# A change to a kernel

A Trainium2 kernel in raw Bass. Each change is traced through the code before it is run; then its result is given, and at the end why.

## The inputs

From the reference program:

~~~python
D_MODEL = 1024
BATCH = 1
SEQ = 1024
DEPTH = 1
DEC_BATCH = 1
DEC_SEQ = 64
PAST_LEN = 1024
CHUNK = 64
N_PAST_CHUNKS = 8
ATTN_REACH = N_PAST_CHUNKS * CHUNK
BAND = (N_PAST_CHUNKS + 1) * CHUNK
N_HEADS_A = 8
HEAD_DIM_A = 64
D_ATTN = N_HEADS_A * HEAD_DIM_A
REL_CLIP = 256
N_REL = 2 * REL_CLIP + 1
ATTN_SCALE = HEAD_DIM_A ** -0.5
N_HEADS_B = 4
DK_B = 128
DV_B = 128
D_RNN = N_HEADS_B * DK_B
IN_WIDTHS = (D_ATTN, D_ATTN, D_ATTN, D_RNN, D_RNN, D_RNN, D_RNN, D_MODEL, D_MODEL)
D_IN = sum(IN_WIDTHS)
IN_SPLITS = tuple(sum(IN_WIDTHS[:i + 1]) for i in range(len(IN_WIDTHS) - 1))
PEER_HEADS = 8
N_KEYS = 128
N_EXPERTS = N_KEYS * N_KEYS
PEER_HALF = 128
PEER_TOPK = 16
PEER_BLOCK = 128
EPS = 1e-6
kernel_name = 'streaming_hybrid_bandattn_hgrn2_peer'
_drawn_inputs = setup_inputs
def setup_inputs(seed: int = 0) -> dict:
    key = jax.random.key(seed)
    ks = jax.random.split(key, 20)
    def nrm(k, shape, scale):
        return jax.random.normal(k, shape, jnp.float32) * scale
    a_len = min(ATTN_REACH, PAST_LEN)
    return {
        'x_prompt': nrm(ks[0], (BATCH, SEQ, D_MODEL), 1.0),
        'x_sample': nrm(ks[1], (DEC_BATCH, DEC_SEQ, D_MODEL), 1.0),
        'cache_attn_k': nrm(ks[2], (DEPTH, DEC_BATCH, a_len, N_HEADS_A, HEAD_DIM_A), 1.0),
        'cache_attn_v': nrm(ks[3], (DEPTH, DEC_BATCH, a_len, N_HEADS_A, HEAD_DIM_A), 1.0),
        'state_hgrn': nrm(ks[4], (DEPTH, DEC_BATCH, N_HEADS_B, DK_B, DV_B), 0.5),
        'norm_mix': 1.0 + nrm(ks[5], (DEPTH, D_MODEL), 0.05),
        'w_in': nrm(ks[6], (DEPTH, D_MODEL, D_IN), D_MODEL ** -0.5),
        'rel_bias': nrm(ks[7], (DEPTH, N_HEADS_A, N_REL), 0.2),
        'lb_logits': nrm(ks[8], (DEPTH + 1, D_RNN), 0.1),
        'hgrn_norm': 1.0 + nrm(ks[9], (DEPTH, N_HEADS_B, DV_B), 0.05),
        'w_branch_a': nrm(ks[10], (DEPTH, D_ATTN, D_MODEL), D_ATTN ** -0.5),
        'w_branch_b': nrm(ks[11], (DEPTH, D_RNN, D_MODEL), D_RNN ** -0.5),
        'w_out': nrm(ks[12], (DEPTH, D_MODEL, D_MODEL), D_MODEL ** -0.5),
        'norm_ffn': 1.0 + nrm(ks[13], (DEPTH, D_MODEL), 0.05),
        'peer_query': nrm(ks[14], (DEPTH, D_MODEL, PEER_HEADS * 2 * PEER_HALF), D_MODEL ** -0.5),
        'peer_subkeys': nrm(ks[15], (DEPTH, 2, PEER_HEADS, N_KEYS, PEER_HALF), PEER_HALF ** -0.5),
        'peer_u': nrm(ks[16], (DEPTH, N_EXPERTS, D_MODEL), D_MODEL ** -0.5),
        'peer_v': nrm(ks[17], (DEPTH, N_EXPERTS, D_MODEL), PEER_HEADS ** -0.5),
        'norm_final': 1.0 + nrm(ks[18], (D_MODEL,), 0.05),
    }
def setup_inputs(seed=0):
    import zlib
    import numpy as np
    out = dict(_drawn_inputs(seed))
    spreads = {}
    factors = {'rel_bias': 3.104}
    for name, (base, spread) in spreads.items():
        noise = np.random.default_rng([zlib.crc32(name.encode()), seed]).standard_normal(out[name].shape)
        drawn = base * np.exp(spread * noise) if base else spread * noise
        out[name] = jnp.asarray(drawn.astype(out[name].dtype))
    for name, factor in factors.items():
        out[name] = (out[name] * factor).astype(out[name].dtype)
    return out
~~~

## The kernel

This version passes the check below. Parts that the changes do not touch are left out, as marked.

~~~python
from contextlib import ExitStack
import concourse.bass as bass
from concourse import mybir
F32 = mybir.dt.float32
U32 = mybir.dt.uint32
ALU = mybir.AluOpType
ACT = mybir.ActivationFunctionType
AX = mybir.AxisListType.X
P = 128
D = 1024
DK = D // P
SEQ = 1024
DEC = 64
CH = 64
# ... lines 15 to 30 left out
NL = 6
LEVELS = [32, 16, 8, 4, 2, 1]
SAMPLE = 8
GROUPS = [[(0, 128, 0)], [(1, 128, 0), (2, 128, 128)], [(3, 128, 0), (4, 128, 128)],
          [(5, 128, 0), (6, 128, 128)], [(SAMPLE, 64, 0), (7, 128, 64)]]
NG = len(GROUPS)
NT = sum(len(g) for g in GROUPS)
WG = 256
MOST = max(len(g) for g in GROUPS)
SG = [g for g in range(NG) if any(t[0] == SAMPLE for t in GROUPS[g])][0]
# ... lines 41 to 53 stand in the diff
    return PH // 2 if tid == SAMPLE else PH
TILES = [t for g in GROUPS for t in g]
HEAD = [(tn, h) for tn, t in enumerate(TILES) for h in range(heads_in(t[0]))]
FIRST = [HEAD.index((tn, 0)) for tn in range(NT)]
HEADS = len(HEAD)
# ... lines 59 to 68 stand in the diff
    nt = len(GROUPS[g])
    nh = sum(heads_in(t[0]) for t in GROUPS[g])
    a = [6.0, 2.5, 0.5, 1.5, 0.5, 3.0] + [2.0] * nt
# ... lines 72 to 78 left out
    before = [(s, x) for s, costs in zip("ABCDEFGHI", (a, b, c, d, e, f, gg, h, [4.0])) for x in costs]
# ... lines 80 to 86 left out
def units():
    out = []
    norm = {3: 0, 6: 1, 9: 2}
    for m in range(HEADS + 2):
        now = []
        for k in range(TOPK):
            for q, step in top_at(m, k):
                now.append(("T", q, step))
            now.append(("R", m, k))
# ... lines 96 to 108 left out
    for stage, _ in slices(0)[0][:slices(0)[1]]:
# ... lines 110 to 127 left out
        for q, stage, _ in todo[at:]:
# ... lines 129 to 151 left out
    rows, taken = [], {}
# ... lines 153 to 164 left out
    rows, _ = row_table()
# ... lines 166 to 186 left out
    for g, _, it in order():
# ... lines 188 to 194 left out
        for _ in left:
# ... lines 196 to 236 left out
    slot, turn, before = [], [], []
# ... lines 238 to 245 left out
def build(nc, x_prompt, x_sample, cache_k, cache_v, state_in, norm_mix, w_in, rel_bias, lb_logits,
# ... lines 247 to 251 left out
    early = sum(len(mine) for mine, _, _, first, _ in sets if products[first][0] == 0 and products[first][1] != "I")
    block_slot, block_turn, block_before = weight_slots(len(blocks), early)
    last_product = {}
    for mine, _, _, first, end in sets:
# ... lines 256 to 261 left out
    for _, _, _, first, end in sets:
        set_ends.setdefault(products[first][:2], []).append(end - 1)
    att = [(g, h, ti) for g in range(NG) for h in range(HA) for ti in range(len(GROUPS[g]))]
    att_no = {s: n for n, s in enumerate(att)}
    tile_no = {(g, ti): n for n, (g, ti) in enumerate((g, ti) for g in range(NG) for ti in range(len(GROUPS[g])))}
    norm_no = {}
    for g in range(NG):
        for s in "AH":
            for ti in range(len(GROUPS[g])):
                norm_no[g, s, ti] = len(norm_no)
    norm_batch = {(g, s): 2 * g + n for g in range(NG) for n, s in enumerate("AH")}
    top_no = {}
    for g in range(NG):
        for ti in range(len(GROUPS[g])):
            for h in range(heads_in(GROUPS[g][ti][0])):
                top_no[g, ti, h] = len(top_no)
    rows_in, taken = row_table()
# ... lines 279 to 289 stand in the diff
        def sb(name, shape, dt=F32):
            return ctx.enter_context(nc.sbuf_tensor(name, shape, dt))
        def sem(name):
            return ctx.enter_context(nc.semaphore(name))
        PS = ctx.enter_context(nc.psum_tensor("PS", [P, 8, 512], F32))
        xp_row = PS[:, 4:6, :].rearrange("p a b -> p (a b)")
        flat = PS[:, :, :].rearrange("p a b -> p (a b)")
        masks = sb("masks", [P, NL + 1, P])
        ident = masks[:, NL, :]
        sel = sb("sel", [P, DEC])
        gain_mix = sb("gain_mix", [P, DK])
        lbl = sb("lbl", [P, 2, HB])
        lb = sb("lb", [P, HB])
        one_lb = sb("one_lb", [P, HB])
        iota16 = sb("iota16", [P, TOPK])
        restart = sb("restart", [P, WG])
        xnT = sb("xnT", [P, DK, WG])
        kT = sb("kT", [P, CB, KV * P])
        v = sb("v", [P, KV, DA])
        T12 = sb("T12", [P, 2, MOST, DA])
# ... lines 310 to 312 left out
        wring = sb("wring", [P, NW, 2048])
        S_tile = sb("S_tile", [P, HB, 2, P])
        S_mid = sb("S_mid", [P, HB, P])
        ss = sb("ss", [P, 8])
        rstd = sb("rstd", [P, 8])
        idx = sb("idx", [P, LISTS * P], U32)
# ... lines 319 to 327 stand in the diff
        wk = sb("wk", [P, 2, TOPK])
        esum = sb("esum", [P, 2])
        erstd = sb("erstd", [P, 2])
        def cut(ap, *shape):
            names = "abcd"[:len(shape)]
            if len(shape) == 1:
                return ap
            return ap.rearrange(f"p ({' '.join(names)}) -> p {' '.join(names)}", **dict(zip(names, shape)))
        def part(at, *shape):
# ... lines 337 to 339 left out
            return cut(arena[:, 20 * WG + at:20 * WG + at + n], *shape)
        M = cut(arena[:, 0:8 * WG], DK, WG)
        Q = cut(arena[:, 8 * WG:12 * WG], CB, WG)
        K2 = cut(arena[:, 12 * WG:16 * WG], CB, WG)
        Q2 = cut(arena[:, 16 * WG:20 * WG], CB, WG)
        kC = cut(arena[:, 0:2048], CB, 4 * P)
        vC = cut(arena[:, 12 * WG:12 * WG + 2048], 4, DA)
        kS = part(2624, CB, DEC)
        vS = part(2880, DA)
        hx = part(2 * D, 2, D)
        xn = part(4 * D, 2, D)
        gain_ffn = part(6 * D, D)
# ... lines 352 to 359 left out
        sg = part(0, DK, WG)
        E = part(0, NL + 1, HB, P)
# ... lines 362 to 368 stand in the diff
        ob = part(6912, HB, P)
        ssq = part(7424, HB)
# ... lines 371 to 380 left out
        held = ring[:, HELD + 2:HELD + 4, :].rearrange("p a b -> p (a b)")
        def weight_block(b):
# ... lines 383 to 385 left out
            return ring[:, 2 * n - 2:2 * n, :].rearrange("p a b -> p (a b)").rearrange("p (k n) -> p k n", k=4)
        def in_held(at, *shape):
# ... lines 388 to 390 left out
            return cut(held[:, at:at + n], *shape)
        held_s1 = ring[:, HELD:HELD + 2, :].rearrange("p a b -> p (a b)").rearrange("p (h a b) -> p h a b", h=PH, a=2)
# ... lines 393 to 400 left out
        sk = cut(ring[:, 0:2, :].rearrange("p a b -> p (a b)"), 16, P)
        skTs = cut(ring[:, 2:4, :].rearrange("p a b -> p (a b)"), 16, P)
        lb_in, ss_set = sem("lb_in"), sem("ss_set")
        const_in, rel_in, sk_in, relE, rel_out, sk_tr, sk_cp, sk_out, consts, lb_d, lb_a, state_loaded = [
            sem(n) for n in ("const_in", "rel_in", "sk_in", "relE", "rel_out", "sk_tr", "sk_cp", "sk_out",
                             "consts", "lb_d", "lb_a", "state_loaded")]
        dve_chain = sem("dve_chain")
        top_chain = sem("top_chain")
        merged = sem("merged")
        w_in_sem = [sem(f"w_landed{n}") for n in range(NWE)]
        pj_ready = sem("pj_ready")
        pj_free = [sem("pj_free0"), sem("pj_free1")]
        x_in, n_sq, n_ms, n_rt, n_rs, xn_ready, tr_ready = [sem(n) for n in (
            "x_in", "n_sq", "n_ms", "n_rt", "n_rs", "xn_ready", "tr_ready")]
        tr_free = sem("tr_free")
        kc_in, vc_in, kt_tr, kt_cp, kv_out = [sem(n) for n in ("kc_in", "vc_in", "kt_tr", "kt_cp", "kv_out")]
        bias_in = [sem("bias_in0"), sem("bias_in1")]
        at_sc, at_biased, at_max, at_exp, at_pT, at_ptc, at_pv, at_rinv, at_oa = [sem(n) for n in (
            "at_sc", "at_biased", "at_max", "at_exp", "at_pT", "at_ptc", "at_pv", "at_rinv", "at_oa")]
        oT_tr, oT_cp = sem("oT_tr"), sem("oT_cp")
        f_fg, f_ln = sem("f_fg"), sem("f_ln")
        hg_am = sem("hg_am")
        hg_D, hg_E, hg_kq, hg_L, hg_at, hg_red, hg_kdT, hg_kdc, hg_st, hg_S, hg_o, hg_oc, hg_ms, hg_rt, hg_ob, \
# ... lines 424 to 435 stand in the diff
        diag_made, v_added = sem("diag_made"), sem("v_added")
        e_gelu, e_w, e_sq, e_ms, e_rt, e_y, y_out, e_rs = [sem(n) for n in (
            "e_gelu", "e_w", "e_sq", "e_ms", "e_rt", "e_y", "y_out", "e_rs")]
# ... lines 439 to 441 left out
        def geometry(g, ti):
            tid, rows, _ = GROUPS[g][ti]
            return rows, (REACH + DEC if tid == SAMPLE else P * (min(tid, 4) + 1))
# ... lines 445 to 450 left out
        def place(n, W=WG):
            _, _, t, kind, _, _, i = products[n]
            bank = PS[:, 2 * sets[t][1] + i, :]
            return bank.rearrange("p (c t) -> p c t", c=2)[:, :, 0:W] if kind == "fm" else bank
# ... lines 455 to 458 left out
            return pj_free[pair], base + n - first + 1
        tile_rows = [rows for _, rows, _ in TILES]
# ... lines 461 to 469 stand in the diff
        tile_at = [(g, ti) for g in range(NG) for ti in range(len(GROUPS[g]))]
        xn_done = [norm_no[g, "H", ti] + 1 for g, ti in tile_at]
        k_tiles = {g: [ti for ti, (tid, _, _) in enumerate(GROUPS[g]) if tid >= 4] for g in range(NG)}
        kt_before = {g: sum(len(k_tiles[q]) for q in range(g)) for g in range(NG + 1)}
        x_tiles, loads = {}, 0
        for g in range(NG):
            loads += len(GROUPS[g])
# ... lines 477 to 489 stand in the diff
                sp.dma_start(x_of(0, "A", ti)[0:rows], rows_of(xp, xs, tid)).then_inc(x_in, 16)
            def load_weights(b):
# ... lines 492 to 502 left out
            sp.dma_start(state_prompt[0, 0].rearrange("h k v -> k h v"), S_tile[:, :, (tile_ids[-1] + 1) % 2, :]).then_inc(st_out, 16)
            sp.wait_ge(kv_out, 32 * 5)
            sp.wait_ge(st_out, 32)
            sp.wait_ge(y_out, 16 * 9)
        @block.gpsimd
        def _(pool):
            pool.memset(ident, 0.0).then_inc(consts, 1)
            pool.wait_ge(consts, 1)
            pool.affine_select(out=ident, in_=ident, compare_op=ALU.not_equal, fill=1.0, base=0,
# ... lines 512 to 514 left out
            pool.memset(masks[:, 0:NL, :], 0.0).then_inc(consts, 1)
# ... lines 516 to 529 left out
            pool.wait_ge(consts, 16)
            for lev, s in enumerate(LEVELS):
                m = masks[:, lev, :].rearrange("p (b w) -> p b w", w=2 * s)
# ... lines 533 to 560 stand in the diff
                    pool.wait_ge(dve_used if who == "dve" else pe_used, seq + 1)
                at = list_at(q) + k
                pool.indirect_dma_start(
                    ring[:, SLOT[n], :], None, u_tab if kind == "u" else v_tab,
                    bass.IndirectOffsetOnAxis(ap=idx[:, at:at + 1], axis=0)).then_inc(row_in[SLOT[n]], 16)
        @block.tensor
        def _(pe):
            def product(n, j, u, done, act_in):
                g, _, t, kind, _, _, i = products[n]
# ... lines 570 to 577 left out
                for k in range(4):
                    kk = 4 * j + k
                    if kind == "fm":
                        W = width(g)
                        mm = pe.matmul(place(n, W)[:, u], w[:, k, (2 * i + u) * P:(2 * i + u + 1) * P], act_in[:, kk, 0:W],
                                       start=(kk == 0 and u == 0), stop=(kk == end), skip_group_check=True)
                    else:
                        _, rows, c0 = GROUPS[g][i]
                        mm = pe.matmul(place(n)[0:rows], act_in[:, kk, c0:c0 + rows], w[:, k, :],
                                       start=(kk == 0), stop=(kk == end), skip_group_check=True)
                if done:
                    mm.then_inc(pj_ready, 1)
            def turn_rows(g, s, ti):
                tid, rows, c0 = GROUPS[g][ti]
                pe.wait_ge(xn_ready, norm_no[g, s, ti] + 1)
                for half in range(2):
# ... lines 594 to 596 left out
                    for k in range(4):
                        kk = 4 * half + k
                        mm = pe.transpose(PS[:, m % 4, k * P:k * P + rows], xn_of(g, s, ti)[0:rows, kk * P:(kk + 1) * P],
                                          ident[0:rows, 0:rows])
                    mm.then_inc(tr_ready, 1)
            pe.wait_ge(consts, 2)
            def mix(g):
                tiles = GROUPS[g]
                nt = len(tiles)
                W = width(g)
# ... lines 607 to 611 left out
                pe.wait_ge(tr_free, n_tr(g, "A", nt - 1) + 2)
# ... lines 613 to 620 left out
                for i, (src, rows) in enumerate(turns):
                    for c in range(CB):
                        mm = pe.transpose(PS[0:rows, i, c * P:(c + 1) * P], src[:, c, 0:rows], ident[:, :])
                    mm.then_inc(kt_tr, 1)
                if g == SG:
                    pe.wait_ge(kc_in, 16)
                    for t in range(4):
# ... lines 628 to 630 left out
                        for c in range(CB):
                            mm = pe.transpose(PS[:, i % 4, c * P:(c + 1) * P], kc[:, t, c * P:(c + 1) * P],
                                              ident[:, :])
                        mm.then_inc(kt_tr, 1)
# ... lines 635 to 647 left out
                def scores(step):
# ... lines 649 to 658 left out
                    for n, (kk, _, nk) in enumerate(keys_of(ti)):
                        mm = pe.matmul(flat[0:rows, at + n * P:at + n * P + nk], q,
                                       kk[p0:p0 + 64, h // 2, 0:nk], start=True, stop=True)
                    mm.then_inc(at_sc, 1)
                def turn_weights(step):
# ... lines 664 to 669 left out
                    for n, (_, _, nk) in enumerate(keys_of(ti)):
                        mm = pe.transpose(flat[0:nk, turned_at(i, n):turned_at(i, n) + rows],
                                          sc[0:rows, i % 2, n * P:n * P + nk], ident[0:rows, 0:rows])
                    mm.then_inc(at_pT, 1)
                def values(step):
# ... lines 675 to 681 left out
                    for n, (_, vv, nk) in enumerate(kv):
                        mm = pe.matmul(PS[0:rows, 3, 256:320], pt[0:nk, i % 2, n * P:n * P + rows],
                                       vv[0:nk, h * 64:(h + 1) * 64], start=(n == 0), stop=(n == len(kv) - 1))
                    mm.then_inc(at_pv, 1)
# ... lines 686 to 696 left out
                for ti, (tid, rows, c0) in enumerate(tiles):
                    for c in range(CB):
                        mm = pe.transpose(PS[:, 2 + ti, c * P:c * P + rows], T1[0:rows, ti, c * P:(c + 1) * P],
                                          ident[0:rows, 0:rows])
                    mm.then_inc(oT_tr, 1)
# ... lines 702 to 711 left out
                for ti, (tid, rows, c0) in enumerate(tiles):
# ... lines 713 to 733 left out
                    def turn_keys(h):
# ... lines 735 to 741 left out
                        pe.transpose(PS[0:rows, 3, 0:P], E[:, NL, h, 0:rows], ident[:, :]).then_inc(hg_kdT, 1)
                    def outputs(h):
# ... lines 744 to 751 left out
                        for c in range(nch):
                            mm = pe.matmul(PS[c * CH:(c + 1) * CH, 2, 0:P], ecum[:, h, c * CH:(c + 1) * CH],
                                           s_in if c == 0 else S_mid[:, h, :], start=False, stop=True,
                                           skip_group_check=True)
                        mm.then_inc(hg_o, 1)
                    for h in range(HB):
# ... lines 758 to 769 left out
                        for c in range(nch):
                            mm = pe.matmul(PS[:, 3 - c, P:2 * P], kdT[c * CH:(c + 1) * CH, :],
                                           T1[c * CH:(c + 1) * CH, ti, h * P:(h + 1) * P], start=True, stop=True)
                        mm.then_inc(hg_st, 1)
                        if g == 0:
# ... lines 775 to 778 left out
                            for k in range(4):
                                mm = pe.transpose(PS[:, 6 + h % 2, k * P:(k + 1) * P], sk[:, 4 * h + k, :], ident[:, :])
                            mm.then_inc(sk_tr, 1)
# ... lines 782 to 789 left out
                    for h in range(HB):
                        mm = pe.transpose(PS[:, 3, h * P:h * P + rows], ob[0:rows, h, :], ident[0:rows, 0:rows])
                    mm.then_inc(hg_oT, 1)
# ... lines 793 to 808 left out
                pe.wait_ge(tr_free, n_tr(g, "H", nt - 1) + 2)
# ... lines 810 to 813 left out
                def key_scores(i):
# ... lines 815 to 823 left out
                    for r0, hh in ((0, h), (DEC, h + PH // 2)) if tid == SAMPLE else ((0, h),):
                        for p in range(2):
                            mm = pe.matmul(PS[r0:r0 + rows, 2 + o % 2, p * P:(p + 1) * P], qp[:, 2 * hh + p, c0:c0 + rows],
                                           skT[:, (p * PH + hh) * P:(p * PH + hh + 1) * P], start=True, stop=True)
                    mm.then_inc(tk_sc, 1)
# ... lines 829 to 834 left out
                for i in range(len(turns)):
# ... lines 836 to 846 left out
                    if i + 1 < len(turns):
                        key_scores(i + 1)
# ... lines 849 to 862 stand in the diff
                    return
                q = m - 2
                tn = HEAD[q][0]
                rows = tile_rows[tn]
# ... lines 867 to 871 left out
                for half in range(2):
                    mm = pe.matmul(PS[0:rows, 6 + half, :], diag[:, seq % ND, 0:rows],
                                   ring[:, SLOT[n], 512 * half:512 * (half + 1)],
                                   start=(seq == pe_of[tn][0]), stop=(seq == pe_of[tn][-1] and tn != stn),
                                   skip_group_check=True)
                mm.then_inc(pe_used, 1)
            interleave(mix, unit)
        @block.scalar
        def _(act):
            with nc.allow_non_contiguous_dma(reason="small vectors laid over partitions"):
                act.dma_start(rel_raw, rel_bias[0]).then_inc(rel_in, 16)
                act.dma_start(gain_mix[:, :], norm_mix[0].rearrange("(k p) -> p k", p=P)).then_inc(const_in, 16)
                act.dma_start(lbl[:, :, :], lb_logits.rearrange("a (h p) -> p a h", p=P)).then_inc(lb_in, 16)
# ... lines 885 to 891 stand in the diff
                if bh >= 2:
                    q = att_no[((bh - 2) // HA, (bh - 2) % HA, len(GROUPS[(bh - 2) // HA]) - 1)]
# ... lines 894 to 898 left out
            def norm_squares(g, s):
                for ti, (tid, rows, c0) in enumerate(GROUPS[g]):
                    act.activation(xn[0:rows, ti, :], x_of(g, s, ti)[0:rows], ACT.Square,
                                   accum_out=ss[0:rows, ti:ti + 1]).then_inc(n_sq, 1)
            def norm_root(g, s):
                act.wait_ge(n_ms, norm_batch[g, s] + 1)
                act.activation(rstd[:, 0:len(GROUPS[g])], ss[:, 0:len(GROUPS[g])], ACT.Sqrt).then_inc(n_rt, 1)
# ... lines 906 to 914 left out
            def mix(g):
                tiles = GROUPS[g]
                nt = len(tiles)
                W = width(g)
# ... lines 919 to 924 left out
                if g == 1:
                    act.dma_start(gain_f[:, :], bass.AP(norm_final.tensor, 0, [[0, P], [1, D]])).then_inc(gf_in, 16)
# ... lines 927 to 933 left out
                act.wait_ge(x_in, x_tiles[g, "A"])
# ... lines 935 to 941 left out
                for ti, (tid, rows, c0) in enumerate(tiles):
                    act.activation(xn[0:rows, ti, :], x_of(g, "A", ti)[0:rows], ACT.Copy, scale=rstd[0:rows, ti:ti + 1])\
                       .then_inc(xn_ready, 1)
# ... lines 945 to 957 left out
                for n, _, _, done in parts[g, "B"]:
# ... lines 959 to 961 left out
                    _, _, _, kind, what, c, ti = products[n]
# ... lines 963 to 982 left out
                for i_, ti in enumerate(k_tiles[g]):
                    tid, rows, _ = tiles[ti]
                    act.wait_ge(kt_tr, kt + i_ + 1)
                    act.activation(T2[0:rows, ti, :], PS[0:rows, i_, :], ACT.Copy).then_inc(kt_cp, 1)
# ... lines 987 to 1061 left out
                if any(k_tiles[q] for q in range(g + 1)):
                    act.wait_ge(kv_out, 32 * sum(len(k_tiles[q]) for q in range(g + 1)))
# ... lines 1064 to 1070 left out
                for i_, (n, _, _, done) in enumerate(parts[g, "E"]):
# ... lines 1072 to 1077 left out
                    _, _, _, kind, what, c, ti = products[n]
# ... lines 1079 to 1094 left out
                for ti, (tid, rows, c0) in enumerate(tiles):
# ... lines 1096 to 1103 left out
                    def keys_turned(h):
# ... lines 1105 to 1108 left out
                        act.activation(kdT[0:rows, :], PS[0:rows, 3, 0:P], ACT.Copy).then_inc(hg_kdc, 1)
# ... lines 1110 to 1119 left out
                    for h in range(HB):
# ... lines 1121 to 1123 left out
                        if g == 0:
                            act.wait_ge(sk_tr, h + 1)
                            act.activation(skTs[:, 4 * h:4 * h + 4, :], PS[:, 6 + h % 2, :].rearrange("p (a b) -> p a b", a=4),
                                           ACT.Copy).then_inc(sk_cp, 1)
# ... lines 1128 to 1135 left out
                    if tid == SAMPLE:
                        act.wait_ge(hg_S, HB * (stn + 1))
# ... lines 1138 to 1144 left out
                    act.activation(Q2[:, :, c0:c0 + rows],
                                   PS[:, 3, :].rearrange("p (c t) -> p c t", c=CB)[:, :, 0:rows], ACT.Copy)\
                       .then_inc(hg_obc, 1)
                    if ti == nt - 1:
# ... lines 1149 to 1151 left out
                        load_x(g, "H")
                        act.dma_start(gain_ffn, bass.AP(norm_ffn.tensor, 0, [[0, P], [1, D]])).then_inc(gain_in, 16)
# ... lines 1154 to 1157 left out
                for n in set_ends[g, "H"]:
                    act.wait_ge(*freed(n))
                norm_squares(g, "H+")
                yield
                yield
                norm_root(g, "H")
                yield
                yield
                for ti, (tid, rows, c0) in enumerate(tiles):
                    for half in range(2):
                        m = n_tr(g, "H", ti) + half
                        act.wait_ge(tr_ready, m + 1)
# ... lines 1170 to 1178 stand in the diff
                qn = by_stage[g, "I"]
                def copy_queries(a, b):
                    for n in qn[2 * a:2 * b]:
                        act.wait_ge(pj_ready, n + 1)
                        c = products[n][5]
                        act.activation(qp[:, c:c + 2, 0:W], place(n, W), ACT.Copy).then_inc(free_sem(n), 1)
                def copy_scores(i):
                    ti, h = turns[i]
                    o = top_no[g, ti, h]
                    act.wait_ge(tk_sc, o + 1)
                    if o >= tops:
# ... lines 1190 to 1196 stand in the diff
                for i in range(len(turns)):
                    o = top_no[g, turns[i][0], turns[i][1]]
# ... lines 1199 to 1206 left out
                    if i + 1 < len(turns):
                        copy_scores(i + 1)
                        if i + 2 == len(turns) and g + 1 < NG:
                            load_x(g + 1, "A")
# ... lines 1211 to 1216 left out
            def make_diag(q, k):
                rows = tile_rows[HEAD[q][0]]
# ... lines 1219 to 1223 left out
                act.activation(diag[:, seq % ND, 0:rows], sel[:, :] if rows == DEC else ident, ACT.Copy,
                               scale=wk[:, q % 2, k:k + 1]).then_inc(diag_made, 1)
            def unit(kind, m, k):
# ... lines 1227 to 1240 stand in the diff
                elif kind == "T":
                    if k == 4:
                        top_weights(m)
                elif kind == "G":
                    act.wait_ge(dve_used, taken["u", m, TOPK - 1][2] + 1)
                    act.activation(glu[:, m % 2, :], hid[:, m % 2, :], ACT.Gelu).then_inc(e_gelu, 1)
                elif kind == "F":
                    tn, step = m, k
# ... lines 1249 to 1262 stand in the diff
            chain = [0]
            def link(ins):
# ... lines 1265 to 1338 left out
            def norm_mean(g, s):
                nt = len(GROUPS[g])
                dve.wait_ge(n_sq, norm_no[g, s, nt - 1] + 1)
                dve.tensor_scalar(ss[:, 0:nt], ss[:, 0:nt], 1.0 / D, EPS, ALU.mult, ALU.add).then_inc(n_ms, 1)
# ... lines 1343 to 1365 left out
            def mix(g):
                tiles = GROUPS[g]
                W = width(g)
# ... lines 1369 to 1378 left out
                dve.wait_ge(n_rt, norm_batch[g, "A"] + 1)
# ... lines 1380 to 1423 left out
                if g == SG:
                    dve.wait_ge(kv_out, 32 * sum(len(k_tiles[q]) for q in range(g + 1)))
# ... lines 1426 to 1506 left out
                for ti, (tid, rows, c0) in enumerate(tiles):
# ... lines 1508 to 1519 left out
                    for h in range(HB):
# ... lines 1521 to 1541 left out
                        if ft == stn + 1:
                            dve.wait_ge(st_out, 16)
                        s_in = S_tile[:, h, s_slot if tid == SAMPLE else tid % 2, :]
                        i = dve.scalar_tensor_tensor(out=S_mid[:, h, :], in0=s_in, scalar=elast[:, h, 0:1],
                                                     in1=PS[:, 3, P:2 * P], op0=ALU.mult, op1=ALU.add)
                        if nch == 2:
                            link(i)
                            i = dve.scalar_tensor_tensor(out=S_tile[:, h, (tid + 1) % 2, :], in0=S_mid[:, h, :],
                                                         scalar=elast[:, h, 1:2], in1=PS[:, 2, P:2 * P],
# ... lines 1551 to 1563 left out
                    yield
                    yield
# ... lines 1566 to 1576 stand in the diff
                                      ALU.add).then_inc(free_sem(n), 1)
                late = []
                for n, _, _, done in parts[g, "H"]:
# ... lines 1580 to 1587 left out
                norm_mean(g, "H")
                yield
                yield
# ... lines 1591 to 1601 stand in the diff
                yield
                for ti in range(nt):
                    yield
# ... lines 1605 to 1614 left out
            def unit(kind, m, k):
                if kind == "T":
                    next(routes[m])
                elif kind == "W":
# ... lines 1619 to 1623 left out
                elif kind == "R":
                    if m < HEADS:
                        n, _, seq = taken["u", m, k]
# ... lines 1627 to 1636 stand in the diff
                        dve.wait_ge(row_in[SLOT[n]], 16 * (TURN[n] + 1))
                        row = ring[:, SLOT[n], :]
                        dve.tensor_tensor_reduce(row, row, xp_row, 1.0, 0.0, ALU.mult, ALU.add,
                                                 hid[:, m % 2, k:k + 1]).then_inc(dve_used, 1)
# ... lines 1641 to 1647 stand in the diff
                        dve.wait_ge(row_in[SLOT[n]], 16 * (TURN[n] + 1))
                        dve.wait_ge(dve_used, latest[0])
                        dve.scalar_tensor_tensor(out=acc[:, s, :], in0=ring[:, SLOT[n], :],
                                                 scalar=wk[:, q % 2, k:k + 1], in1=acc[:, s, :],
# ... lines 1652 to 1664 stand in the diff
                           .then_inc(v_added, 1)
                elif kind == "F":
                    tn, step = m, k
                    rows, s = tile_rows[tn], tn % 2
                    if step == 1:
                        dve.wait_ge(e_sq, tn + 1)
                        dve.tensor_scalar(esum[0:rows, s:s + 1], esum[0:rows, s:s + 1], 1.0 / D, EPS, ALU.mult, ALU.add)\
                           .then_inc(e_ms, 1)
                    elif step == 2:
                        dve.wait_ge(e_rt, tn + 1)
# ... lines 1675 to 1681 stand in the diff
        "lb_logits", "hgrn_norm", "w_branch_a", "w_branch_b", "w_out", "norm_ffn", "peer_query", "peer_subkeys",
        "peer_u", "peer_v", "norm_final"]
_FLAT = {"peer_u": 1, "peer_v": 1}
_OUTS = [(1, SEQ, D), (1, DEC, D), (1, 1, 512, HA, 64), (1, 1, 512, HA, 64), (1, 1, HB, P, P),
         (1, 1, DEC, HA, 64), (1, 1, DEC, HA, 64), (1, 1, HB, P, P)]
def kernel(**inputs):
# ... lines 1688 to 1693 left out
    for name in _INS:
# ... lines 1695 to 1698 left out
        args.append(nc.dram_tensor(f"in_{name}", a.shape, _mybir.dt.from_np(a.dtype), kind="ExternalInput").ap())
    for i, shape in enumerate(_OUTS):
        args.append(nc.dram_tensor(f"out_{i}", shape, _mybir.dt.float32, kind="ExternalOutput").ap())
# ... lines 1702 to 1705 left out
~~~

## The check

Each version is built for the chip and then run in the instruction-level simulator with its race detector on. The run must end, and the outputs must be finite and agree with the reference within bounds. A version can fail by a data race, a semaphore race, a deadlock, NaN or inf, wrong values, a read of memory that it has not written, or a refusal by the build. The simulator fills memory that was never written with NaN and refuses most reads of bytes that still belong to an earlier tile.

## Change 1, to the kernel above

~~~diff
--- before.py
+++ after.py
@@ -41,13 +41,13 @@
 KV = 6
 NW = 3
 NWE = 6
-R = 15
+R = 13
 ND = 6
 LISTS = 3
 ALL_ON_PE = "IF"
 NONE_ON_PE = "BDEGH"
 LEAD = 16
-HELD = 11
+HELD = 9
 def width(g):
     return sum(t[1] for t in GROUPS[g])
 def heads_in(tid):
@@ -59,10 +59,6 @@
 tops = heads_in(GROUPS[0][0][0])
 def last_head(q):
     return q + 1 == HEADS or HEAD[q + 1][1] == 0
-def kept(g, ti):
-    return ti == 0 and GROUPS[g][ti][0] != SAMPLE
-def through(g):
-    return sum(1 for q in range(g) for ti in range(len(GROUPS[q])) if not kept(q, ti))
 def tiles_to(g):
     return sum(len(t) for t in GROUPS[:g])
 def slices(g):
@@ -279,11 +275,9 @@
     diag_at = weights_at()
     made_to = [sum(len(ON_PE[p]) for p in range(q + 1)) for q in range(HEADS)]
     pe_of = [[taken["v", q, k][2] for q in range(HEADS) if HEAD[q][0] == tn for k in ON_PE[q]] for tn in range(NT)]
-    h_scr = nc.dram_tensor("h_scr", (SEQ + DEC, D), F32, kind="Internal").ap()
     rel_line = nc.dram_tensor("rel_line", (HA, 768), F32, kind="Internal").ap()
     rel_scr = nc.dram_tensor("rel_scr", (HA, P, NEAR), F32, kind="Internal").ap()
     sk_scr = nc.dram_tensor("sk_scr", (P, 16 * P), F32, kind="Internal").ap()
-    xn_scr = nc.dram_tensor("xn_scr", (SEQ + DEC, D), F32, kind="Internal").ap()
     def rows_of(ap_prompt, ap_sample, tid):
         return ap_sample if tid == SAMPLE else ap_prompt[tid * P:(tid + 1) * P, :]
     with ExitStack() as ctx:
@@ -319,9 +313,9 @@
         gates = sb("gates", [P, LISTS * P])
         arena = sb("arena", [P, 20 * WG + 7680])
         ring = sb("ring", [P, R, D])
-        xt = sb("xt", [P, D])
+        xt = sb("xt", [P, 2, D])
         gain_f = sb("gain_f", [P, D])
-        acc = sb("acc", [P, 2, D])
+        acc = sb("acc", [P, 3, D])
         diag = sb("diag", [P, ND, P])
         hid = sb("hid", [P, 2, TOPK])
         glu = sb("glu", [P, 2, TOPK])
@@ -362,7 +356,7 @@
         Lq = part(3584, NL, P)
         Lk = part(4352, NL, P)
         Am = part(5120, NL + 1, P)
-        L2 = cut(ring[:, HELD:HELD + 2, :].rearrange("p a b -> p (a b)")[:, 0:2 * NL * P], 2, NL, P)
+        L2 = cut(ring[:, HELD + 2:HELD + 4, :].rearrange("p a b -> p (a b)")[:, 0:2 * NL * P], 2, NL, P)
         attnT = part(6016, 2, P)
         ecum = part(6272, HB, P)
         kdT = part(6784, P)
@@ -424,12 +418,11 @@
             hg_oT, hg_obc, st_out = [sem(n) for n in (
                 "hg_D", "hg_E", "hg_kq", "hg_L", "hg_at", "hg_red", "hg_kdT", "hg_kdc", "hg_st", "hg_S", "hg_o",
                 "hg_oc", "hg_ms", "hg_rt", "hg_ob", "hg_oT", "hg_obc", "st_out")]
-        h_out = sem("h_out")
         skT_in, tk_sc, tk_cp, tk_done, tk_cv, tk_exp = [sem(n) for n in (
             "skT_in", "tk_sc", "tk_cp", "tk_done", "tk_cv", "tk_exp")]
         gain_in, gf_in, rel_mid, gh_in, acc_clear, folded = [sem(n) for n in (
             "gain_in", "gf_in", "rel_mid", "gh_in", "acc_clear", "folded")]
-        xt_in = [sem("xt_in0"), sem("xt_in1")]
+        xt_in = sem("xt_in")
         xp_made = sem("xp_made")
         row_in = [sem(f"row_in{r}") for r in range(R)]
         dve_used, pe_used = sem("dve_used"), sem("pe_used")
@@ -461,9 +454,6 @@
         tile_ids = [tid for tid, _, _ in TILES]
         stn = tile_ids.index(SAMPLE)
         s_slot = (tile_ids[stn + 1] + 1) % 2
-        via_acc = [kept(g, ti) for g in range(NG) for ti in range(len(GROUPS[g]))]
-        xt_landed = [sum(48 if tile_ids[t] == SAMPLE else 0 if via_acc[t] else 32 for t in range(tn % 2, tn + 1, 2))
-                     for tn in range(NT)]
         def list_at(q):
             tn, h = HEAD[q]
             return tn % LISTS * P + h * TOPK
@@ -477,13 +467,12 @@
             x_tiles[g, "A"] = 16 * loads
             loads += len(GROUPS[g]) - (1 if g < 2 else 0)
             x_tiles[g, "H"] = 16 * loads
-        h_landed = [32 * through(g) for g in range(NG + 1)]
         def x_of(g, s, ti):
-            if kept(g, ti) and g < 2 or s == "H+" and kept(g, ti):
-                return acc[:, tiles_to(g) % 2, :]
+            if ti == 0 and g < 2 or s == "H+":
+                return acc[:, (tiles_to(g) + ti) % 3, :]
             return hx[:, ti, :]
         def xn_of(g, s, ti):
-            return xt[:, :] if s == "H" and kept(g, ti) else xn[:, ti, :]
+            return xt[:, (tiles_to(g) + ti) % 2, :] if s == "H" else xn[:, ti, :]
         @block.sync
         def _(sp):
             for ti, (tid, rows, _) in enumerate(GROUPS[0]):
@@ -533,28 +522,17 @@
                 nb = P // (2 * s)
                 pool.affine_select(out=m, in_=m, compare_op=ALU.is_ge, fill=0.0, base=s - 1,
                                    pattern=[[2 * s, nb], [0, 2 * s]], channel_multiplier=-1).then_inc(consts, 1)
-            def load_tile(tn):
-                g, ti = tile_at[tn]
-                tid, rows, _ = GROUPS[g][ti]
-                if via_acc[tn]:
-                    return
-                pool.wait_ge(h_out, h_landed[g + 1])
-                if tn >= 1:
-                    pool.wait_ge(xp_made, 2 * tn)
-                if tn >= 2:
-                    pool.wait_ge(e_sq, tn - 1)
-                    pool.wait_ge(y_out, 16 * (tn - 1))
-                pool.dma_start(xt[0:rows, :], xn_scr[tid * P:tid * P + rows, :]).then_inc(xt_in[tn % 2], 16)
-                if tid == SAMPLE:
-                    pool.dma_start(xt[DEC:P, :], xn_scr[tid * P:tid * P + rows, :]).then_inc(xt_in[tn % 2], 16)
-                    pool.memset(acc[DEC:P, tn % 2, :], 0.0).then_inc(acc_clear, 1)
-                pool.dma_start(acc[0:rows, tn % 2, :], h_scr[tid * P:tid * P + rows, :]).then_inc(xt_in[tn % 2], 16)
+            def second_half():
+                pool.wait_ge(xn_ready, xn_done[stn])
+                pool.dma_start(xt[DEC:P, stn % 2, :], xt[0:DEC, stn % 2, :]).then_inc(xt_in, 16)
+                pool.wait_ge(y_out, 16 * (stn - 2))
+                pool.memset(acc[DEC:P, stn % 3, :], 0.0).then_inc(acc_clear, 1)
             for n, (m, kind, q, k) in enumerate(rows_in):
                 tn, h = HEAD[q]
                 g, ti = tile_at[tn]
                 if kind == "u" and k == 0:
-                    if h == 0:
-                        load_tile(tn)
+                    if h == 0 and tn == stn:
+                        second_half()
                     pool.wait_ge(tk_done, top_no[g, ti, h] + 1)
                 if PREV[n] is not None:
                     _, who, seq = taken[rows_in[PREV[n]][1:]]
@@ -849,14 +827,13 @@
                     yield
             def unit(kind, m, k):
                 if kind == "S" and m == stn:
-                    pe.wait_ge(xt_in[m % 2], xt_landed[m])
                     pe.wait_ge(acc_clear, 1)
                     on_dve = [taken["v", q, k_][2] for q in range(FIRST[m], FIRST[m] + heads_in(SAMPLE))
                               for k_ in range(TOPK) if k_ not in ON_PE[q]]
                     if on_dve:
                         pe.wait_ge(dve_used, on_dve[-1] + 1)
                     for half in range(2):
-                        mm = pe.matmul(PS[0:DEC, 6 + half, :], ident[:, DEC:P], acc[:, m % 2, 512 * half:512 * (half + 1)],
+                        mm = pe.matmul(PS[0:DEC, 6 + half, :], ident[:, DEC:P], acc[:, m % 3, 512 * half:512 * (half + 1)],
                                        start=False, stop=True, skip_group_check=True)
                     mm.then_inc(folded, 1)
                 if kind != "R" or m < 2 or k not in ON_PE[m - 2]:
@@ -885,7 +862,7 @@
             act.wait_ge(consts, 2)
             def load_x(g, s):
                 for ti, (tid, rows, _) in enumerate(GROUPS[g]):
-                    if s == "A" or g >= 2 or not kept(g, ti):
+                    if s == "A" or g >= 2 or ti > 0:
                         act.dma_start(x_of(g, s, ti)[0:rows], rows_of(xp, xs, tid)).then_inc(x_in, 16)
             def load_bias(g, h):
                 bh = g * HA + h
@@ -1170,9 +1147,6 @@
                         act.activation(xnT[:, 4 * half:4 * half + 4, c0:c0 + rows],
                                        PS[:, m % 4, :].rearrange("p (c t) -> p c t", c=4)[:, :, 0:rows], ACT.Copy)\
                            .then_inc(tr_free, 1)
-                    if not kept(g, ti):
-                        act.dma_start(h_scr[tid * P:tid * P + rows, :], hx[0:rows, ti, :]).then_inc(h_out, 16)
-                        act.dma_start(xn_scr[tid * P:tid * P + rows, :], xn[0:rows, ti, :]).then_inc(h_out, 16)
                     yield
                 turns = [(ti, h) for ti in range(nt) for h in range(heads_in(tiles[ti][0]))]
                 both = 2 if tiles[0][0] == SAMPLE else 1
@@ -1190,7 +1164,6 @@
                         act.wait_ge(tk_done, o - 1)
                     act.activation(scores_of(o), PS[:, 2 + o % 2, 0:2 * P].rearrange("p (a b) -> p a b", a=2), ACT.Copy)\
                        .then_inc(tk_cp, 1)
-                act.wait_ge(h_out, h_landed[g + 1])
                 copy_queries(0, both)
                 copy_scores(0)
                 yield
@@ -1227,14 +1200,13 @@
                 if kind == "R":
                     if m < HEADS and k == 0 and HEAD[m][1] == 0:
                         tn = HEAD[m][0]
-                        if via_acc[tn]:
-                            act.wait_ge(xn_ready, xn_done[tn])
-                        else:
-                            act.wait_ge(xt_in[tn % 2], xt_landed[tn])
+                        act.wait_ge(xn_ready, xn_done[tn])
+                        if tn == stn:
+                            act.wait_ge(xt_in, 16)
                         if tn >= 1:
                             act.wait_ge(dve_used, taken["u", m - 1, TOPK - 1][2] + 1)
                         for half in range(2):
-                            act.activation(PS[:, 4 + half, :], xt[:, 512 * half:512 * (half + 1)], ACT.Copy)\
+                            act.activation(PS[:, 4 + half, :], xt[:, tn % 2, 512 * half:512 * (half + 1)], ACT.Copy)\
                                .then_inc(xp_made, 1)
                     for q, k_ in diag_at.get((m, k), []):
                         make_diag(q, k_)
@@ -1249,14 +1221,14 @@
                     rows, s = tile_rows[tn], tn % 2
                     if step == 0:
                         act.wait_ge(v_added, 2 * tn + 2)
-                        act.activation(xt[0:rows, :], acc[0:rows, s, :], ACT.Square,
+                        act.activation(xt[0:rows, s, :], acc[0:rows, tn % 3, :], ACT.Square,
                                        accum_out=esum[0:rows, s:s + 1]).then_inc(e_sq, 1)
                     elif step == 1:
                         act.wait_ge(e_ms, tn + 1)
                         act.activation(erstd[0:rows, s:s + 1], esum[0:rows, s:s + 1], ACT.Sqrt).then_inc(e_rt, 1)
                     elif step == 2:
                         act.wait_ge(e_y, tn + 1)
-                        act.dma_start(rows_of(y_prompt[0], y_sample[0], tile_ids[tn]), acc[0:rows, s, :]).then_inc(y_out, 16)
+                        act.dma_start(rows_of(y_prompt[0], y_sample[0], tile_ids[tn]), acc[0:rows, tn % 3, :]).then_inc(y_out, 16)
             interleave(mix, unit)
         @block.vector
         def _(dve):
@@ -1566,11 +1538,11 @@
                 yield from gated(g, "G", W)
                 dve.wait_ge(x_in, x_tiles[g, "H"])
                 T = tiles_to(g)
-                if kept(g, 0) and T >= 2:
-                    dve.wait_ge(y_out, 16 * (T - 1))
                 def add_out(n):
                     c, ti = products[n][5:7]
                     rows = tiles[ti][1]
+                    if T + ti >= 3:
+                        dve.wait_ge(y_out, 16 * (T + ti - 2))
                     dve.wait_ge(pj_ready, n + 1)
                     dve.tensor_tensor(x_of(g, "H+", ti)[0:rows, c:c + 512], place(n)[0:rows],
                                       x_of(g, "H", ti)[0:rows, c:c + 512],
@@ -1591,11 +1563,10 @@
                 dve.wait_ge(gain_in, 16 * (g + 1))
                 dve.wait_ge(n_rt, norm_batch[g, "H"] + 1)
                 link(dve.reciprocal(rstd[:, 0:nt], rstd[:, 0:nt]))
-                if kept(g, 0) and T >= 1:
-                    dve.wait_ge(xp_made, 2 * T)
-                if kept(g, 0) and T >= 2:
-                    dve.wait_ge(e_sq, T - 1)
                 for ti, (tid, rows, c0) in enumerate(tiles):
+                    if T + ti >= 2:
+                        dve.wait_ge(xp_made, 2 * (T + ti - 1))
+                        dve.wait_ge(e_sq, T + ti - 1)
                     dve.scalar_tensor_tensor(out=xn_of(g, "H", ti)[0:rows], in0=x_of(g, "H+", ti)[0:rows],
                                              scalar=rstd[0:rows, ti:ti + 1],
                                              in1=gain_ffn[0:rows, :], op0=ALU.mult, op1=ALU.mult).then_inc(xn_ready, 1)
@@ -1627,10 +1598,7 @@
                         tn = HEAD[m][0]
                         s = tn % 2
                         if k == 0:
-                            if via_acc[tn]:
-                                dve.wait_ge(xn_ready, xn_done[tn])
-                            else:
-                                dve.wait_ge(xt_in[s], xt_landed[tn])
+                            dve.wait_ge(xn_ready, xn_done[tn])
                             dve.wait_ge(xp_made, 2 * tn + 2)
                             if m >= 2:
                                 dve.wait_ge(e_gelu, m - 1)
@@ -1641,7 +1609,7 @@
                     if m >= 2 and k not in ON_PE[m - 2]:
                         q = m - 2
                         n, _, seq = taken["v", q, k]
-                        s = HEAD[q][0] % 2
+                        s = HEAD[q][0] % 3
                         dve.wait_ge(e_w, q + 1)
                         if HEAD[q][0] == stn:
                             dve.wait_ge(acc_clear, 1)
@@ -1652,13 +1620,11 @@
                                                  op0=ALU.mult, op1=ALU.add).then_inc(dve_used, 1)
                         latest[0] = seq + 1
                 elif kind == "S":
-                    rows, s = tile_rows[m], m % 2
+                    rows, s = tile_rows[m], m % 3
                     dve.wait_ge(pe_used, pe_of[m][-1] + 1)
                     if m == stn:
                         dve.wait_ge(folded, 1)
                     dve.wait_ge(dve_used, latest[0])
-                    if not via_acc[m]:
-                        dve.wait_ge(xt_in[s], xt_landed[m])
                     for half in range(2):
                         part_ = slice(512 * half, 512 * (half + 1))
                         dve.tensor_tensor(acc[0:rows, s, part_], PS[0:rows, 6 + half, :], acc[0:rows, s, part_], ALU.add)\
@@ -1675,7 +1641,7 @@
                         dve.reciprocal(erstd[0:rows, s:s + 1], erstd[0:rows, s:s + 1]).then_inc(e_rs, 1)
                         dve.wait_ge(e_rs, tn + 1)
                         dve.wait_ge(gf_in, 16)
-                        dve.scalar_tensor_tensor(out=acc[0:rows, s, :], in0=acc[0:rows, s, :], scalar=erstd[0:rows, s:s + 1],
+                        dve.scalar_tensor_tensor(out=acc[0:rows, tn % 3, :], in0=acc[0:rows, tn % 3, :], scalar=erstd[0:rows, s:s + 1],
                                                  in1=gain_f[0:rows, :], op0=ALU.mult, op1=ALU.mult).then_inc(e_y, 1)
             interleave(mix, unit)
 _INS = ["x_prompt", "x_sample", "cache_attn_k", "cache_attn_v", "state_hgrn", "norm_mix", "w_in", "rel_bias",
~~~

### Trace

1. Hunks in order.
 - Constants: `R` 15→13, `HELD` 11→9. `kept` and `through` go.
 - DRAM scratch `h_scr` and `xn_scr` goes.
 - `xt` becomes [P,2,D], `acc` [P,3,D]; `ring` loses two rows.
 - `L2` becomes `ring[:, HELD+2:HELD+4]`, still rows 11 and 12.
 - Semaphore `h_out` goes; `xt_in` becomes one semaphore.
 - `via_acc`, `xt_landed` and `h_landed` go; `x_of` and `xn_of` index `acc` by tile % 3 and `xt` by tile % 2.
 - Pool: `load_tile` becomes `second_half`, an SBUF-to-SBUF DMA and a memset, for the sample tile only.
 - PE: the fold reads `acc[:, m % 3]`, without its `xt_in` wait.
 - ACT: `load_x` condition, no scratch stores, new waits before xp, slots of Square and of the y store.
 - DVE: `y_out` wait inside `add_out`; `xp_made` and `e_sq` waits per tile in the norm; `acc` slots in R, S and F.

2. Numbers. The tiles in order are tn 0 (g0), 1 and 2 (g1), 3 and 4 (g2), 5 and 6 (g3), 7 = sample and 8 (g4). `tiles_to` gives T = 0, 1, 3, 5, 7, and `stn` is 7. Prompt tiles have 8 heads, so tile 0 owns heads 0..7 and tile 1 starts at head 8. The sample tile has 4.

3. Space: `xt` and `acc` each gain 4096 bytes per partition and `ring` loses 8192. The net is 0, so space closes.

4. Overlap in `ring`: `L2` lies in rows 11 and 12, which are now `held`; `held_s1` is rows 9 and 10. Extra weight blocks sit at `ring[:, 2*n-2:2*n]`; which n occur stands in part in omitted lines. If the highest is 5, rows 8 and 9 are touched, which would explain keeping `L2` off row 9. In g0 nothing has been routed yet when `L2` is used, so that group is safe against `held`. Whether `L2` is used in g1 at all lies in omitted lines, so this place stays open.

5. Are the bytes of the sample's doubled half present? Pool waits `xn_ready >= xn_done[7]`, then copies `xt[0:64, 1]` to `xt[64:128, 1]`. ACT waits `xt_in >= 16` before it reads. A partition-shifting DMA between SBUF tensors has dim 0 as its partition on both sides and is legal. The former user of the slot is tile 5; DVE waits `xp_made >= 12` and `e_sq >= 6` before the write that increments `xn_ready`. The copy is ordered.

6. `acc[DEC:P, 7 % 3 = 1]`: the former owner is tile 4. Pool waits `y_out >= 16*5`, the stores of tiles 0..4. The fold and the DVE accumulation wait `acc_clear`. The fold also reads rows 0..63, through zeros of `ident[:, DEC:P]`. Those were written by DVE before the sample's `xn_ready`, which precedes its gathers. This closes.

7. The new wait in `add_out`, for t = T + ti ≥ 3, is `y_out >= 16*(t-2)`: tiles 0..t-3 stored. For g2, t = 3 wants tile 0 and t = 4 wants tile 1. Tile 1 is two tiles before tile 3, the next group's first. Its last value rows run at m = 17, in tile 2's heads, which g1's own routing feeds. There is no need for g2's result there. Whether the interleave places its F step before g2's stage H lies in `slices` and `order`, partly omitted, so the placement is not settled here.

8. The waits in the norm: before tile t ≥ 2, `dve.wait_ge(xp_made, 2*(t-1))` and `dve.wait_ge(e_sq, t-1)`. `e_sq` rises once per tile, in ACT's F step 0. Old code waited only for ti = 0, with `e_sq >= T-1`, the square of tile T-2. The new first tile wants the same count. The second tile t = T+1 wants `e_sq >= T`, hence the square of tile T-1, the last tile of the group before. Can that square happen before this norm?

9. By hand for g1, T = 1. For ti = 0, t = 1 and there is no wait; DVE writes `xt[:, 1]` and increments `xn_ready`. For ti = 1, t = 2: `xp_made >= 2`, which tile 0's copy gives, and `e_sq >= 1`, the square of tile 0. ACT's F for tile 0 begins with `act.wait_ge(v_added, 2)`, incremented by DVE's unit S of tile 0. S must take in the values of head 7. Both PE and DVE process values with `q = m - 2`, so head 7 belongs to R units with m = 9, and S stands after them in the common unit list. The S position is omitted, but a sum closed before head 7 would not be tile 0's sum.

10. What does DVE need to get through m = 8? R(8, 0) takes `taken["u", 8, k]` and waits `row_in[SLOT[n]]`. Head 8 is tile 1, head 0. Pool issues that row after `pool.wait_ge(tk_done, top_no[1,0,0] + 1)`, which is 9. Tops 0..7 are g0's, so the ninth belongs to g1's own routing, which reads g1's key scores.

11. What gives g1's scores? PE forms the queries in g1 after `pe.wait_ge(tr_free, n_tr(g, "H", nt - 1) + 2)`, so both tiles of the group must have been transposed and copied. `turn_rows(g, "H", 1)` starts with `pe.wait_ge(xn_ready, norm_no[g, s, ti] + 1)`, incremented only by the DVE norm of tile 2. That is the instruction standing behind `e_sq >= 1`.

12. The cycle: norm of tile 2 → square of tile 0 → S(0) on DVE → R(8, k) and R(9, k) on DVE → u rows of head 8 → `tk_done` 9 → scores of g1 → `tr_free` of tile 2 → norm of tile 2. Does the place of the units in the interleave matter? If R(8, 0) is issued before the norm, DVE stops at `xn_ready`; if after, at `e_sq`. Both stand in one in-order DVE stream and neither order lets the other go first.

13. Could a yield between the two norms help? The loop body shows none, and a yield would not change step 11, since the query product needs tile 2 as well. Could tile 0's square come from another place? The only increment of `e_sq` is F step 0. The later groups repeat it: g2 tile 4 wants `e_sq >= 3`, whose tile 2 needs m = 24 and 25, heads of tile 3.

14. Cause of the tight wait: tile T+1 shares slot (T+1) % 2 with tile T-1, whose Square writes its scratch into the same slot of `xt`. Formerly a second tile's norm went to `xn` in the arena and Pool filled `xt` later, after the earlier tile's end.

15. Weighing. The closed cycle in g1 holds on every schedule, by printed waits. The open place is the `L2`/`held` overlap, with deciding lines omitted. The `y_out` placement of step 7 would only be another stall. The forecast is that DVE never passes `e_sq >= 1` (or the rows of head 8) and the run hangs.

Verdict before the run: it deadlocks (chance of passing: 6 in 100).

### Result

The version deadlocked.

~~~text
DeadlockException: Deadlock detected!
simulate(): machine quiescent with 10 timeline(s) still parked — deadlock:
  Core 0: PE waits for ACT, ACT waits for PE.
  Core 0: PE is stuck at I-11070 (EventSemaphore, just before kernel.py:577): xn_ready (Sem131) is 5 and must be >= 6. ACT I-18897 (Activation, kernel.py:920) would add 1, but comes 196 instructions after I-18564, where ACT is stuck; 12 more instructions would add to it.
  Core 0: ACT is stuck at I-18564 (Activation, kernel.py:1147): tr_ready (Sem132) is 10 and must be >= 11. PE I-11074 (Matmult, kernel.py:577) would add 1, but comes 4 instructions after I-11070, where PE is stuck; 25 more instructions would add to it.
  Core 0: PL is stuck at I-1223 (RegisterMove, just before kernel.py:541): dve_used (Sem200) is 144 and must be >= 145. DVE I-30900 (ISA, kernel.py:1607) would add 1, but comes 4 instructions after I-23087, where DVE is stuck; 1273 more instructions would add to it.
  Core 0: DVE is stuck at I-23087 (TensorScalarPtr, kernel.py:1570): e_sq (Sem206) is 0 and must be >= 1. ACT I-18755 (Activation, kernel.py:1224) would add 1, but comes 109 instructions after I-18564, where ACT is stuck; 8 more
~~~

## Trying a fix

Steps 9 to 14 found it: DVE's e_sq 0 against 1 is tile 2 awaiting tile 0's Square, while PE's xn_ready 6 needs tile 2. The scratch slot must change. Step 7's y_out count also leaves store T-2 uncounted; Pool's count omits store 5.

~~~diff
--- before.py
+++ after.py
@@ -526,5 +526,5 @@
                 pool.wait_ge(xn_ready, xn_done[stn])
                 pool.dma_start(xt[DEC:P, stn % 2, :], xt[0:DEC, stn % 2, :]).then_inc(xt_in, 16)
-                pool.wait_ge(y_out, 16 * (stn - 2))
+                pool.wait_ge(y_out, 16 * (stn - 1))
                 pool.memset(acc[DEC:P, stn % 3, :], 0.0).then_inc(acc_clear, 1)
             for n, (m, kind, q, k) in enumerate(rows_in):
@@ -1222,5 +1222,5 @@
                     if step == 0:
                         act.wait_ge(v_added, 2 * tn + 2)
-                        act.activation(xt[0:rows, s, :], acc[0:rows, tn % 3, :], ACT.Square,
+                        act.activation(xt[0:rows, (tn + 1) % 2, :], acc[0:rows, tn % 3, :], ACT.Square,
                                        accum_out=esum[0:rows, s:s + 1]).then_inc(e_sq, 1)
                     elif step == 1:
@@ -1542,6 +1542,6 @@
                     c, ti = products[n][5:7]
                     rows = tiles[ti][1]
-                    if T + ti >= 3:
-                        dve.wait_ge(y_out, 16 * (T + ti - 2))
+                    if T >= 2:
+                        dve.wait_ge(y_out, 16 * (T - 1))
                     dve.wait_ge(pj_ready, n + 1)
                     dve.tensor_tensor(x_of(g, "H+", ti)[0:rows, c:c + 512], place(n)[0:rows],
@@ -1567,5 +1567,6 @@
                     if T + ti >= 2:
                         dve.wait_ge(xp_made, 2 * (T + ti - 1))
-                        dve.wait_ge(e_sq, T + ti - 1)
+                    if T + ti >= 3:
+                        dve.wait_ge(e_sq, T + ti - 2)
                     dve.scalar_tensor_tensor(out=xn_of(g, "H", ti)[0:rows], in0=x_of(g, "H+", ti)[0:rows],
                                              scalar=rstd[0:rows, ti:ti + 1],
~~~

Square of tile tn now writes tile tn+1's slot, already copied to PSUM, so its next writer is tile tn+3 and tile 2 waits for no Square. Both y_out waits count every store that can be in flight. Space is unchanged. The risks are the placement of tile 5's store before group 4's sums, and the ring overlap of step 4, both resting on omitted lines; they leave the repair likely but not certain. Chance of passing: 77 in 100.

The patched version passed the check.

The run confirms that the patched waits complete and give correct values; it was not run on a chip. The Square and `e_sq` hunks cure the stop and keep the change. That store T-2 can be issued before DVE's wait rested on left-out placement, and the pass bears it out. Store T-2 follows an `e_y` that DVE itself gives, so that `e_y` must stand before the wait that now counts the store, or the patched version would stop. Tile 3's slot needs only store 0. Pool's raised count is already implied through `xn_ready`, since that norm stands behind DVE's wait for store 5.

## Why change 1 failed

Engines meet their own waits in order, and here the semaphores close a cycle; this comes from the code. The same waits would hang a chip (not run). Before the change a second tile's norm wrote `xn`, and Pool filled `xt` later, so only the first tile's norm waited, for the Square of tile T-2. The new scratch slot holds a tile that ACT has already copied; loosening the wait alone would leave the Square of tile T-1 after the norm of tile T+1, by the rest of step 12's chain, so that it could overwrite that norm before ACT copies it.

The trace in hindsight. The first forecast was right, and by the true cause; steps 8 to 12 decided it.

One wording in step 11 is false: `xn_ready` is "incremented only by the DVE norm of tile 2". ACT also increments it for stage A. The sixth increment is still that norm's in order: g0 A, g0 H, two of g1 A, two of g1 H.

The printed stop is shorter than step 12's cycle: ACT stands at `tr_ready`, before tile 0's Square, and Pool at `dve_used`, not at `tk_done`.

Step 4's `L2` place rested on left-out lines; the patched version keeps it and passes, which settles it for the simulator. Step 7's placement did not stall either, even with the first tile's `y_out` count raised.

To carry over. When a buffer is rotated per tile and a scratch write shares its slots, work out which earlier tile each reuse wait asks for, and check that finishing that tile does not need the data the waiting instruction is about to produce.
